# A change to a kernel

A Trainium2 kernel in Tile. Each change is traced through the code before it is run; then its result is given, and at the end why.

## The inputs

From the reference program:

~~~python
D_MODEL = 1024
BATCH = 1
SEQ = 256
DEPTH = 2
N_GROUPS = 4
GROUP_WIDTH = D_MODEL // N_GROUPS
MIX_WIDTH = N_GROUPS * GROUP_WIDTH
HEAD_DIM = 64
GROUP_HEADS = GROUP_WIDTH // HEAD_DIM
N_IN_SLICES = 10
ROPE_THETA = 10000.0
MOBA_BLOCK = 256
MOBA_TOPK = 3
MOBA_QCHUNK = 16
DILATED_CONFIGS = ((128, 1), (512, 4), (2048, 16))
GMLP_CHUNK = 128
GMLP_GROUPS = 4
CONV_WIDTH = 31
D_FF_DENSE = 2816
N_EXPERTS = 8
TOP_K = 2
D_FF_EXPERT = 3584
MOE_ROW_BLOCK = 256
N_DENSE_LAYERS = (DEPTH + 1) // 2
N_MOE_LAYERS = DEPTH // 2
NORM_EPS = 1e-6
NEG_INF = -1e30
ATTN_SCALE = HEAD_DIM ** -0.5
kernel_name = 'hybrid_moba_dilated_gmlp_conformer_moe_block'
~~~

The reference program's inputs, by name, type and shape:

~~~text
x: float32 [1, 256, 1024]
c: float32 [1, 1024]
positions: int32 [1, 256]
ada_w: float32 [2, 1024, 6144]
ada_b: float32 [2, 6144]
mix_pre_g: float32 [2, 1024]
mix_post_g: float32 [2, 1024]
ffn_pre_g: float32 [2, 1024]
ffn_post_g: float32 [2, 1024]
w_in: float32 [2, 1024, 2560]
w_out: float32 [2, 1024, 1024]
group_out_g: float32 [2, 4, 256]
gmlp_ws: float32 [2, 4, 128, 128]
gmlp_b: float32 [2, 4, 128]
conv_w: float32 [2, 31, 256]
conv_b: float32 [2, 256]
conv_ln_g: float32 [2, 256]
conv_ln_b: float32 [2, 256]
ffn_w_gate: float32 [1, 1024, 2816]
ffn_w_up: float32 [1, 1024, 2816]
ffn_w_down: float32 [1, 2816, 1024]
router_w: float32 [1, 1024, 8]
router_b: float32 [1, 8]
moe_w_gate: float32 [1, 8, 1024, 3584]
moe_w_up: float32 [1, 8, 1024, 3584]
moe_w_down: float32 [1, 8, 3584, 1024]
~~~

## The kernel

This version passes the check below. Parts that the changes do not touch are left out, as marked.

~~~python
import math
from contextlib import ExitStack, contextmanager
from functools import partial
import numpy as _np
import concourse.bass as bass
import concourse.tile as tile
from concourse import mybir
from concourse._compat import with_exitstack
F = mybir.dt.float32
FR = mybir.dt.float32r
I32 = mybir.dt.int32
AF = mybir.ActivationFunctionType
OP = mybir.AluOpType
P = 128
D = 1024
S = 256
KC = D // P
NL = 2
EPS = 1e-6
HD = 64
NE = 8
FF = 2816
FE = 3584
CW = 31
UN = 2048
HU = UN // 2
RAW, RAW1, RAW2, RAW4 = 4, 1, 5, 1
HL = 6
HX, OVER = 4, 3
AHEAD = 2
R0, RND, RND2 = 2, 1, 4
ENDM, LATE = 18, 2
CAPS = (P, 64) * 4
NTH = (7, 0, 6, 1, 5, 2, 4, 3)
MAN = {mybir.EngineType.Pool}
SET = MAN | {mybir.EngineType.DVE, mybir.EngineType.Activation}
ALL = SET | {mybir.EngineType.PE}
BIG = 3.0e38
ADA_V = tuple((1, s) for s in (0, 1, 5, 3, 4))
VEC = {}
_o = 0
for _n, _w in (("c", KC), ("ada_b", NL * 6 * KC), ("mix_pre", NL * KC), ("ffn_pre", NL * KC),
               ("mix_post", NL * KC), ("ffn_post", NL * KC), ("group_g", NL * KC),
               ("conv_w", NL * 2 * CW), ("conv_b", NL * 2), ("gmlp_b", NL * 4), ("router", KC * NE),
               ("freq", 32)):
    VEC[_n] = (_o, _w)
    _o += _w
NV = _o
CON, CON2, CON3 = {}, {}, {}
for _c, _l in ((CON, (("ident", P), ("ones", P), ("upper", P), ("iota", P), ("before", NE * NE))),
               (CON2, (("tri", P), ("maskA", S), ("maskB", S))),
               (CON3, (("nth", NE),))):
    _o = 0
    for _n, _w in _l:
        _c[_n] = (_o, _w)
        _o += _w
    _c[None] = _o
NCON, NCON2, NCON3 = CON.pop(None), CON2.pop(None), CON3.pop(None)
ROWS = {}
_o = 0
for _n, _w in (("ln_g", NL * S), ("ln_b", NL * S)):
    ROWS[_n] = (_o, _w)
    _o += _w
NROW = _o
def fr(ap):
    return ap.bitcast(FR)
@with_exitstack
def kernel_body(ctx: ExitStack, tc: tile.TileContext, a: dict):
    nc = tc.nc
    V, A, G, T, SY = nc.vector, nc.scalar, nc.gpsimd, nc.tensor, nc.sync
    const = ctx.enter_context(tc.tile_pool(name="const", bufs=1))
    rawp = ctx.enter_context(tc.tile_pool(name="rawp", bufs=RAW))
    hip = ctx.enter_context(tc.tile_pool(name="hip", bufs=HL))
    lop = ctx.enter_context(tc.tile_pool(name="lop", bufs=HL))
    small = ctx.enter_context(tc.tile_pool(name="small", bufs=3))
    mmp = ctx.enter_context(tc.tile_pool(name="mmp", bufs=4, space=bass.MemoryType.PSUM))
    trp = ctx.enter_context(tc.tile_pool(name="trp", bufs=2, space=bass.MemoryType.PSUM))
    accp = ctx.enter_context(tc.tile_pool(name="accp", bufs=2, space=bass.MemoryType.PSUM))
    sqp = ctx.enter_context(tc.tile_pool(name="sqp", bufs=1))
    hTp = ctx.enter_context(tc.tile_pool(name="hTp", bufs=1))
    early = ExitStack()
    pre = early.enter_context(tc.tile_pool(name="pre", bufs=1))
    rawp1 = early.enter_context(tc.tile_pool(name="rawp1", bufs=RAW1))
    con = const.tile([P, NCON], F, name="con")
    con2 = pre.tile([P, NCON2], F, name="con2")
    vec = pre.tile([P, NV], F, name="vec")
    rows = pre.tile([P, NROW], F, name="rows")
    rbias = const.tile([P, NE], F, name="rbias")
    posi = const.tile([P, 2], I32, name="posi")
    x = const.tile([P, 2, D], F, name="x")
    gw = pre.tile([P, NL, 4, P], F, name="gw")
    half_ = const.tile([P, 4], F, name="half")
    G.memset(half_, -0.5)
    con3 = {}
    def cn(n):
        if n in CON3:
            o, w = CON3[n]
            return con3[0][:, o:o + w]
        o, w = CON[n] if n in CON else CON2[n]
        return (con if n in CON else con2)[:, o:o + w]
    def vc(n, i, w=KC):
        o = VEC[n][0] + i
        return vec[:, o:o + w]
    ident, ones = cn("ident"), cn("ones")
    def mm_t(name):
        return mmp.tile([P, 512], F, name=name, tag="mm")
    def tr_t(name):
        return trp.tile([P, 4, P], F, name=name, tag="tr")
    def acc_t(name):
        return accp.tile([P, 512], F, name=name, tag="acc")
    def raw_tile(pool):
        return pool.tile([P, UN], F, name="raw", tag="raw")
    def where(src):
        return src() if callable(src) else src
    ring = {"slots": [rawp] * RAW + [rawp1] * RAW1, "n": 0, "ready": [], "last": None}
    def slot():
        if ring.get("first"):
            return ring["first"].pop(0)
        ring["n"] += 1
        return ring["slots"][(ring["n"] - 1) % len(ring["slots"])]
    def load(src, pool=None):
        if ring["ready"]:
            return ring["ready"].pop(0)
        pool = pool or slot()
        t = pool() if callable(pool) else raw_tile(pool)
        src = where(src)
        with ExitStack() as s:
            if ring.get("first") and ring["last"]:
                s.enter_context(tc.issue_after(ring["last"].ins))
            ring["last"] = SY.dma_start(t, src)
        return t
    spill = {}
    def part(raw, i, later=None):
        if spill:
            hi, lo = spill["parts"][i]
        else:
            hi = hip.tile([P, HU], F, name="hi", tag="hi")
            lo = lop.tile([P, HU], F, name="lo", tag="lo")
        A.copy(fr(hi), raw[:, i * HU:(i + 1) * HU])
        def low():
            V.tensor_sub(fr(lo), raw[:, i * HU:(i + 1) * HU], hi)
        low() if later is None else later.append(low)
        return hi, lo
    def split(src):
        raw = load(src)
        return [part(raw, i) for i in range(2)]
    region = ExitStack()
    def order(engines):
        region.close()
        region.enter_context(tc.manual_schedule(engines=engines))
    done = []
    @contextmanager
    def behind():
        with ExitStack() as s:
            for ins in done:
                s.enter_context(tc.issue_after(ins.ins))
            yield
    units, whole = [], set()
    ahead = {"half": 0, "raw": None, "parts": {}, "taken": 0}
    def half(later=None):
        u, i = divmod(ahead["half"], 2)
        if u in whole:
            if i == 0:
                ahead["parts"][u] = load(units[u], ahead["whole"])
            ahead["half"] += 1
        elif u < len(units):
            if i == 0:
                ahead["raw"] = load(units[u], ahead.pop(u, None))
            ahead["parts"].setdefault(u, []).append(part(ahead["raw"], i, later))
            ahead["half"] += 1
    def take():
        u = ahead["taken"]
        ahead["taken"] += 1
        return ahead["parts"][u]
    def mms(todo):
        for ps, xh, xl, w, off, n, first, last in todo:
            hi, o = w[off // HU][0], off % HU
            T.matmul(ps, fr(xh), fr(hi[:, o:o + n]), start=first, stop=False)
            T.matmul(ps, fr(xl), fr(hi[:, o:o + n]), start=False, stop=False)
        for ps, xh, xl, w, off, n, first, last in todo:
            lo, o = w[off // HU][1], off % HU
            T.matmul(ps, fr(xh), fr(lo[:, o:o + n]), start=False, stop=last)
    def rsqrt(dst, ms, k, mul, add):
        t = small.tile([P, k], F, name="nt", tag="nt")
        if isinstance(mul, float):
            ins = V.tensor_scalar(t, ms, mul, add, op0=OP.mult, op1=OP.add)
        else:
            ins = V.scalar_tensor_tensor(t, ms, add, mul, op0=OP.add, op1=OP.add)
        G.tensor_tensor(dst, t, half_[:, :k], op=OP.pow)
        return ins
    aside = {"junk": lambda n: pre.tile([P, n], F, name="junk", tag="junk"),
             "diag": lambda shape: pre.tile(shape, F, name="diag", tag="diag", bufs=1),
             "gate": lambda: pre.tile([P, D], F, name="gate", tag="gate")}
    def meansq(dst, src, n, of):
        return A.activation(aside["junk"](n), src, AF.Square, scale=of ** -0.5, accum_out=dst)
    sil = pre.tile([P, KC], F, name="sil")
    sil32 = pre.tile([P, KC, 32], F, name="sil32")
    sc = pre.tile([P, 2, 2, 32], F, name="sc")
    mod = const.tile([P, NL, 6, KC], F, name="mod")
    def silu_c():
        V.tensor_scalar(sil, vc("c", 0), 0.5, None, op0=OP.mult)
        th = small.tile([P, KC], F, name="cth", bufs=1)
        A.activation(th, sil, AF.Tanh)
        V.scalar_tensor_tensor(sil, th, 1.0, sil, op0=OP.add, op1=OP.mult)
        V.tensor_copy(sil32, sil[:, :, None].to_broadcast([P, KC, 32]))
    def angles():
        with tc.tile_pool(name="ang", bufs=1) as angp:
            posf = angp.tile([P, 2], F, name="posf")
            V.tensor_copy(posf, posi)
            ang = angp.tile([P, 2, 32], F, name="ang")
            for b in range(2):
                V.tensor_scalar(ang[:, b, :], vc("freq", 0, 32), posf[:, b:b + 1], None, op0=OP.mult)
            MAGIC = 12582912.0
            C1 = 6.28125
            C2 = float(_np.float32(_np.round((2 * math.pi - C1) * 2 ** 22) / 2 ** 22))
            C3 = float(_np.float32(2 * math.pi - C1 - C2))
            for i, ph in enumerate((0.25, 0.0)):
                k = angp.tile([P, 2, 32], F, name=f"k{i}")
                V.tensor_scalar(k, ang, 1.0 / (2 * math.pi), ph, op0=OP.mult, op1=OP.add)
                V.tensor_scalar(k, k, MAGIC, None, op0=OP.add)
                V.tensor_scalar(k, k, MAGIC, None, op0=OP.subtract)
                r = angp.tile([P, 2, 32], F, name=f"r{i}")
                V.scalar_tensor_tensor(r, k, -C1, ang, op0=OP.mult, op1=OP.add)
                V.scalar_tensor_tensor(r, k, -C2, r, op0=OP.mult, op1=OP.add)
                V.scalar_tensor_tensor(r, k, -C3, r, op0=OP.mult, op1=OP.add)
                if i == 0:
                    V.tensor_scalar(r, r, math.pi / 2, None, op0=OP.add)
                V.tensor_scalar(r, r, 3.14159, -3.14159, op0=OP.min, op1=OP.max)
                A.activation(sc[:, i], r, AF.Sin)
    def ada_done(l, s, k0=0, w=KC):
        m = mod[:, l, s, k0:k0 + w]
        V.tensor_add(m, m, vc("ada_b", (l * 6 + s) * KC + k0, w))
        if s in (1, 4):
            V.scalar_tensor_tensor(m, m, 1.0, vc("mix_pre" if s == 1 else "ffn_pre", l * KC + k0, w),
                                   op0=OP.add, op1=OP.mult)
        elif s in (2, 5):
            V.tensor_mul(m, m, vc("mix_post" if s == 2 else "ffn_post", l * KC))
    def ada_v(l, ss):
        for s in ss:
            for u in range(4):
                raw = load(a["ada_w"][l, s, u])
                for j in range(2):
                    k = 2 * u + j
                    junk = spare["pool"].tile([P, D], F, name="ajunk", tag="ajunk", bufs=1)
                    V.tensor_tensor_reduce(junk, raw[:, j * D:(j + 1) * D], spare["sil"], 1.0, 0.0, OP.mult, OP.add,
                                           accum_out=mod[:, l, s, k:k + 1])
                if u == 3:
                    ada_done(l, s)
                yield
    def ada_first(s, n):
# ... lines 251 to 259 left out
        acc = sqp.tile([P, 512], F, name="afirst", tag="k4", bufs=2)
# ... lines 261 to 269 left out
    def ada_t(l, s, bank):
# ... lines 271 to 279 left out
        acc = sqp.tile([P, D], F, name="arow", tag="k4", bufs=2)
# ... lines 281 to 290 left out
    def to_all(g, row):
        SY.dma_start(g, bass.AP(tensor=row.tensor, offset=row.offset, ap=[[0, P], [1, D]]))
        return g
    dram = ctx.enter_context(tc.tile_pool(name="dram", bufs=1, space=bass.MemoryType.DRAM))
    def gate_row(l, s):
        tp = tr_t("gps").rearrange("p a b -> p (a b)")[:KC, :P]
        T.transpose(tp, mod[:, l, s, :], ident)
        r = pre.tile([KC, P], F, name="grow", tag="grow")
        A.copy(r, tp)
        row = dram.tile([KC, P], F, name=f"gate{l}{s}")
        SY.dma_start(row, r)
        return row
    def prenorm(l, f):
        hT = [hTp.tile([P, KC, S], F, name=f"hT{i}", tag=f"hT{i}") for i in range(2)]
        xn = {}
        def scale(b):
            st = small.tile([P, 4], F, name="pst", tag="pst")
            for n in range(2):
                sq = meansq(st[:, n:n + 1], x[:, b, n * 512:(n + 1) * 512], 512, D)
            rsqrt(st[:, 2:3], st[:, 0:1], 1, st[:, 1:2], EPS)
            xn[b] = sqp.tile([P, D], F, name="xn", tag="k4", bufs=2)
            for g in range(2):
                sl = slice(g * 512, (g + 1) * 512)
                ins = V.tensor_scalar(xn[b][:, sl], x[:, b, sl], st[:, 2:3], None, op0=OP.mult)
            return ins, sq
        def turn(b):
            hf = sqp.tile([P, KC, P], F, name="hfl", tag="k4", bufs=2)
# ... lines 318 to 333 left out
    def firstnorm(l, f):
        hT, _, _ = prenorm(l, f)
        at = {}
        def normed(xT):
            at[0] = xT
            xn = []
            for b in range(2):
                st = small.tile([P, 4], F, name="pst", tag="pst")
# ... lines 342 to 344 left out
                xn.append(sqp.tile([P, D], F, name="xn", tag="k4", bufs=2))
# ... lines 346 to 356 left out
        def scaled(n):
            for k in range(4 * n, 4 * n + 4):
                sc_ = mod[:, l, 3 * f + 1, k:k + 1]
                if k % 2:
                    A.mul(at[0][:, k, :], at[0][:, k, :], sc_)
                else:
                    V.tensor_scalar(at[0][:, k, :], at[0][:, k, :], sc_, None, op0=OP.mult)
        def shifted(n):
            for k in range(2 * n, 2 * n + 2):
                sh_ = mod[:, l, 3 * f, k:k + 1]
                A.activation(fr(hT[0][:, k, :]), at[0][:, k, :], AF.Identity, bias=sh_)
                V.scalar_tensor_tensor(fr(hT[1][:, k, :]), at[0][:, k, :], sh_, hT[0][:, k, :],
                                       op0=OP.add, op1=OP.subtract)
        return hT, normed, scaled, shifted
    def postnorm(b, y, g, beside=lambda: None):
        st = small.tile([P, 4], F, name="qst", tag="qst")
        tt = sqp.tile([P, D], F, name="pnt", tag="k4", bufs=2)
        for n in range(2):
            meansq(st[:, n:n + 1], y[n], 512, D)
            sl = slice((1 - n) * 512, (2 - n) * 512)
            V.tensor_mul(tt[:, sl], y[1 - n], g[:, sl])
        rsqrt(st[:, 2:3], st[:, 0:1], 1, st[:, 1:2], EPS)
        beside()
        for n in range(2):
            sl = slice(n * 512, (n + 1) * 512)
            V.scalar_tensor_tensor(x[:, b, sl], tt[:, sl], st[:, 2:3], x[:, b, sl], op0=OP.mult, op1=OP.add)
# ... lines 383 to 397 left out
        def rest():
            for fn in fill[2:]:
                fn()
# ... lines 401 to 404 left out
    def mixer(l, hT, pending, close, spare, opening=None):
        with ExitStack() as s:
            mp = s.enter_context(tc.tile_pool(name=f"mx{l}", bufs=1))
            m2 = s.enter_context(tc.tile_pool(name=f"mx2{l}", bufs=2))
            at = {}
            if opening:
                xT = mp.tile([P, KC, S], F, name="xT0", tag="mix")
            else:
                at["mix"] = mp.tile([P, 2, D], F, name="mix", tag="mix")
            qk = mp.tile([P, 2, 4, S], F, name="qk", tag="qk")
            qkT = [qk[:, i] for i in range(2)]
            ahead["whole"] = s.enter_context(tc.tile_pool(name=f"wo{l}", bufs=2))
            vs = mp.tile([P, 2, 512], F, name="vs")
            xp = mp.tile([P, 2, CW - 1 + S], F, name="xp")
# ... lines 419 to 422 left out
            def proj(n, b, u, w, mid=()):
                if u == 0:
                    ps[n, b] = mm_t("proj")
                for j in (0, 2):
                    for fn in mid if j else ():
                        fn()
                    mms([(ps[n, b], hT[0][:, 4 * u + jj, b * P:(b + 1) * P], hT[1][:, 4 * u + jj, b * P:(b + 1) * P], w,
                          jj * 512, 512, u + jj == 0, 4 * u + jj == KC - 1) for jj in (j, j + 1)])
            def rope_a(i, b):
                t1 = m2.tile([P, 8, 2, 32], F, name="t1", tag="w5", bufs=3)
                t2 = m2.tile([P, 8, 2, 32], F, name="t2", tag="w5", bufs=3)
                for f, t in enumerate((t1, t2)):
                    V.tensor_tensor(t.rearrange("p h j i -> p (h j) i"),
                                    ps[1 + i, b].rearrange("p (g i) -> p g i", g=16),
                                    sc[:, f, b, None, :].to_broadcast([P, 16, 32]), op=OP.mult)
                r = m2.tile([P, 8, 2, 32], F, name="roped", tag="w5", bufs=3)
                for j in range(2):
                    V.tensor_tensor(r[:, :, j, :], t1[:, :, j, :], t2[:, :, 1 - j, :], op=OP.add if j else OP.subtract)
                at["rope", i, b] = r
            def rope_b(i, b):
                tp = tr_t("qkp")
                rf = at["rope", i, b].rearrange("p h j i -> p (h j i)")
                for k in range(4):
                    T.transpose(tp[:, k, :], rf[:, k * P:(k + 1) * P], ident)
                A.copy(qkT[i][:, :, b * P:(b + 1) * P], tp)
            def cin_a(b):
                tg = m2.tile([P, S], F, name="tg", tag="w2", bufs=4)
                A.activation(tg, ps[0, b][:, S:], AF.Tanh, scale=0.5)
                at["gl", b] = m2.tile([P, S], F, name="gl", tag="w2", bufs=4)
                V.scalar_tensor_tensor(at["gl", b], tg, 1.0, ps[0, b][:, :S], op0=OP.add, op1=OP.mult)
            def cin_b(b):
                tp = tr_t("glp")
                for h in range(2):
                    T.transpose(tp[:, h, :], at["gl", b][:, h * P:(h + 1) * P], ident)
                A.activation(xp[:, :, CW - 1 + b * P:CW - 1 + (b + 1) * P], tp[:, :2, :], AF.Copy, scale=0.5)
            cy = [mp.tile([P, S], F, name=f"cy{h}") for h in range(2)]
            def taps():
                for t in range(CW):
                    for h in range(2):
                        w = vec[:, VEC["conv_w"][0] + (l * 2 + h) * CW + t:][:, :1]
                        src = xp[:, h, t:t + S]
                        if t == 0:
                            V.tensor_scalar(cy[h], src, w, vc("conv_b", l * 2 + h, 1), op0=OP.mult, op1=OP.add)
                        else:
                            V.scalar_tensor_tensor(cy[h], src, w, cy[h], op0=OP.mult, op1=OP.add)
                        yield
            def cout_a(b):
                if b == 0:
                    at["cst"] = mp.tile([P, 2, 6], F, name="cst")
                    at["cmv"] = mp.tile([P, 2, 2], F, name="cmv")
                    at["crs"] = mp.tile([P, 2], F, name="crs")
# ... lines 474 to 480 left out
                z = m2.tile([P, S], F, name="cz", tag="w2", bufs=4)
# ... lines 482 to 485 left out
                tz = m2.tile([P, S], F, name="tz", tag="w2", bufs=4)
                A.activation(tz, z, AF.Tanh)
                V.scalar_tensor_tensor(at["mix"][:, b, 3 * S:], tz, 1.0, z, op0=OP.add, op1=OP.mult)
            def vcopy(b):
                A.copy(vs[:, b, :], ps[4, b])
            def score(i, b, hs):
                nk = (b + 1) * P
                mask = cn("maskB" if i else "maskA")[:, S - nk:]
                if hs[0] == 0:
                    at["nm", i, b] = small.tile([P, 4], F, name="nm", tag="nm")
                    at["den", i, b] = small.tile([P, 8], F, name="den", tag="den", bufs=4)
                    at["pr", i, b] = mp.tile([P, 4, nk], F, name="pr", tag=f"pr{b}")
                nm, den, pr = at["nm", i, b], at["den", i, b], at["pr", i, b]
                for h in hs:
# ... lines 500 to 503 left out
                    s_ = m2.tile([P, S], F, name="s_", tag="w2", bufs=4)
# ... lines 505 to 508 left out
            def probs(i, b):
                pr = at["pr", i, b]
                pt = at["pt", i, b] = m2.tile([P, 4 * (b + 1), P], F, name="pt", tag=f"pt{b}", bufs=1)
                for g in range(b + 1):
                    tp = tr_t("ptp")
                    for j in range(4):
                        h, kb = divmod(4 * g + j, b + 1)
                        T.transpose(tp[:, j, :], pr[:, h, kb * P:(kb + 1) * P], ident)
                    A.copy(pt[:, 4 * g:4 * g + 4, :], tp)
            def values(i, b):
                pt, den = at["pt", i, b], at["den", i, b]
                o = acc_t("o")
                for h in range(4):
                    for kb in range(b + 1):
                        T.matmul(o[:, h * HD:(h + 1) * HD], pt[:, h * (b + 1) + kb, :],
                                 vs[:, kb, i * S + h * HD:i * S + (h + 1) * HD], start=kb == 0, stop=kb == b)
                V.reciprocal(den[:, 4:], den[:, :4])
                V.tensor_mul(at["mix"][:, b, i * S:(i + 1) * S].rearrange("p (h d) -> p h d", h=4),
                             o[:, :S].rearrange("p (h d) -> p h d", h=4),
                             den[:, 4:, None].to_broadcast([P, 4, HD]))
            def gmlp_a(b):
                if b == 0:
                    at["gst"] = mp.tile([P, 2, 6], F, name="gst")
                    at["gmv"] = mp.tile([P, 2, 2], F, name="gmv")
                    at["grs"] = mp.tile([P, 2], F, name="grs")
                    at["gel"] = mp.tile([P, 2, 512], F, name="gel")
                st, mv, rs, gel = at["gst"], at["gmv"], at["grs"], at["gel"]
                p = ps[3, b]
                sq = m2.tile([P, 512], F, name="gsq", tag="w5", bufs=3)
# ... lines 538 to 544 left out
            def gmlp_b(b):
                mv, rs, gel = at["gmv"], at["grs"], at["gel"]
                vn = m2.tile([P, S], F, name="vn", tag="w2", bufs=4)
# ... lines 548 to 552 left out
                zb = m2.tile([P, S], F, name="zb", tag="w2", bufs=4)
# ... lines 554 to 558 left out
            def group_a(g, b):
                st = small.tile([P, 2], F, name="mst", tag="mst")
                m = at["mix"][:, b, g * S:(g + 1) * S]
                meansq(st[:, 0:1], m, S, S)
                rsqrt(st[:, 1:2], st[:, 0:1], 1, 1.0, EPS)
                V.tensor_scalar(m, m, st[:, 1:2], None, op0=OP.mult)
            def group_b(g, b):
                m = at["mix"][:, b, g * S:(g + 1) * S]
                if not mT:
                    mT[0] = mp.tile([P, KC, S], F, name="mT", tag="qk")
                tp = tr_t("mxp")
                for k in range(2):
                    T.transpose(tp[:, k, :], m[:, k * P:(k + 1) * P], ident)
                for k in range(2):
                    kk = 2 * g + k
                    A.activation(mT[0][:, kk, b * P:(b + 1) * P], tp[:, k, :], AF.Copy,
                                 scale=vc("group_g", l * KC + kk, 1))
            acc = {}
            def out_proj(g, b, w, first, last, mid={}):
                if first:
                    acc[b] = [mm_t("wo2") for _ in range(2)]
                for k in range(2):
                    mid.get(k, lambda: None)()
                    for n in range(2):
                        T.matmul(acc[b][n], mT[0][:, 2 * g + k, b * P:(b + 1) * P],
                                 w[:, k * D + n * 512:k * D + n * 512 + 512], start=first and k == 0, stop=last and k == 1)
            conv = taps()
            def tap(n):
                for _ in range(n):
                    next(conv, None)
            gt = {}
            def gate_a():
                gt[0] = gate_row(l, 2)
            def gate_b():
                gt[0] = to_all(aside["gate"](), gt[0])
# ... lines 594 to 616 left out
            def slot(j):
                for fn, *args in side.get(j, []):
                    fn(*args)
                with ExitStack() as first:
                    if j < 4:
                        first.enter_context(behind())
                    for fn in spare.get(j, []):
                        fn()
                    if j not in ((1, 2, 3) if opening else (24, 25)):
                        half()
            w = {}
            for j, (n, b, u) in enumerate(order0 if opening else order1):
# ... lines 629 to 632 left out
                if j == (3 if opening else 1):
                    pending()
                    if opening:
                        at["mix"] = mp.tile([P, 2, D], F, name="mix", tag="mix")
# ... lines 637 to 642 left out
            def last(b, mid={}):
                if b == 0:
                    slot(24)
                out_proj(2, b, w0, False, False, mid)
                if b == 0:
                    slot(25)
                out_proj(3, b, w1, False, True, {k - 2: fn for k, fn in mid.items()})
            return close(last, lambda b: acc[b], lambda: gt[0])
    def dense(l, hT, pending, close, spare):
        with ExitStack() as s:
            fp = s.enter_context(tc.tile_pool(name="ffn", bufs=1))
            f2 = spare["pool"] = s.enter_context(tc.tile_pool(name="ffn2", bufs=2))
            aT = [fp.tile([P, FF // P, S], F, name=f"aT{i}") for i in range(2)]
# ... lines 656 to 658 left out
            spare["sil"] = fp.tile([P, D], F, name="silr")
            def slot():
                j = pos["j"]
                pos["j"] += 1
                for fn, *args in later.pop(j, []):
                    fn(*args)
                with ExitStack() as first:
                    if j < 4:
                        first.enter_context(behind())
                    for fn in spare.get(j, []):
                        fn()
                    half()
            def soon(d, *fn):
                later.setdefault(pos["j"] + d, []).append(fn)
# ... lines 673 to 687 left out
            def silu(i, n, b, p):
                res[i, b] = f2.tile([P, 512], F, name="g_", tag="g_", bufs=4)
                A.activation(res[i, b][:, :n], p[:, :n], AF.Silu)
            def times(i, n, b, p):
                V.tensor_mul(res[i, b][:, :n], res[i, b][:, :n], p[:, :n])
            def turned(i, n, b):
                tp = tr_t("atp")
                for k in range(n // P):
                    T.transpose(tp[:, k, :], res[i, b][:, k * P:(k + 1) * P], ident)
                sl = (slice(None), slice(4 * i, 4 * i + n // P), slice(b * P, (b + 1) * P))
                A.copy(fr(aT[0][sl]), tp[:, :n // P, :])
                V.tensor_sub(fr(aT[1][sl]), tp[:, :n // P, :], aT[0][sl])
# ... lines 700 to 721 left out
            def dn(u, b, w):
                for j in range(2):
                    k = 2 * u + j
                    sl = (slice(None), k, slice(b * P, (b + 1) * P))
                    mms([(acc[b][n], aT[0][sl], aT[1][sl], w, j * D + n * 512, 512, k == 0, k == FF // P - 1)
                         for n in range(2)])
# ... lines 728 to 733 left out
            def last(b):
                for u in range(2):
                    if b == 0:
                        slot()
                    dn(nu - 2 + u, b, wl[u])
            return close(last, lambda b: acc[b], lambda: spare["gate"])
    lg = const.tile([P, 2, NE], F, name="lg")
    rx = const.tile([P, 2], F, name="rx")
    above = const.tile([P, 2, NE], F, name="above")
    sel = const.tile([P, 2, NE], F, name="sel")
    srx = const.tile([P, 2, NE], F, name="srx")
    rank = const.tile([P, 2, NE], F, name="rank")
    wr = const.tile([P, KC, NE], F, name="wr")
    psr = {}
    def warm(n):
        for _ in range(n):
            T.matmul(psr["warm"], ident, con[:, :512], start=True, stop=True)
    def router(l):
        ws = pre.tile([P, KC, NE], F, name="ws")
        cs = pre.tile([P, NE], F, name="cs")
        w = vc("router", 0, KC * NE).rearrange("p (k e) -> p k e", k=KC)
        V.tensor_tensor(wr, w, mod[:, l, 4, :, None].to_broadcast([P, KC, NE]), op=OP.mult)
        V.tensor_tensor(ws, w, mod[:, l, 3, :, None].to_broadcast([P, KC, NE]), op=OP.mult)
        V.tensor_reduce(cs, ws.rearrange("p k e -> p e k"), axis=mybir.AxisListType.X, op=OP.add)
        cp = tr_t("cps").rearrange("p a b -> p (a b)")
        T.matmul(cp[:, :NE], ones, cs, start=True, stop=True)
        V.tensor_add(rbias, rbias, cp[:, :NE])
        psr["xt"] = hTp.tile([P, KC, S], F, name="xt", tag="hT1")
    def turnx(b):
        st = small.tile([P, 4], F, name="rst", tag="pst")
        ps = [tr_t("rps") for _ in range(2)]
        def turned():
            for g in range(2):
                for k in range(4):
                    T.transpose(ps[g][:, k, :], x[:, b, (4 * g + k) * P:(4 * g + k + 1) * P], ident)
        def square(g):
            meansq(st[:, g:g + 1], x[:, b, g * 512:(g + 1) * 512], 512, D)
        def copied(g, copy):
            copy(psr["xt"][:, 4 * g:4 * g + 4, b * P:(b + 1) * P], ps[g])
        def factor():
            rsqrt(rx[:, b:b + 1], st[:, 0:1], 1, st[:, 1:2], EPS)
        return turned, square, copied, factor
    def logits(b):
        if b == 0:
            psr["lg"] = acc_t("logits")
        p = psr["lg"][:, b * NE:(b + 1) * NE]
        for k in range(KC):
            T.matmul(p, psr["xt"][:, k, b * P:(b + 1) * P], wr[:, k, :], start=k == 0, stop=k == KC - 1)
        psr[b] = p
# ... lines 783 to 788 left out
        V.tensor_tensor(ge, ge, cn("before").rearrange("p (e f) -> p e f", e=NE), op=OP.is_ge)
# ... lines 790 to 798 left out
    def ranks(b):
        V.tensor_copy(rank[:, b], psr["rank"][:, b * NE:(b + 1) * NE])
# ... lines 801 to 822 left out
    def moe(l):
        with ExitStack() as s:
            ep = s.enter_context(tc.tile_pool(name="moe", bufs=1))
            e2 = s.enter_context(tc.tile_pool(name="moe2", bufs=2))
            rp = s.enter_context(tc.tile_pool(name="route", bufs=1))
            pools = ("yp", 1), ("htp", 2), ("xp", 1), ("rawp3", 1), ("rawp4", RAW4), ("rawp2", RAW2), ("rawp5", 1)
            yp, htp, xp, rawp3, rawp4, rawp2, rawp5 = [
                s.enter_context(tc.tile_pool(name=n, bufs=k, reuse_waits="tile")) for n, k in pools]
            turns = [rawp] * R0 + [rawp2] * RAW2 + [rawp] * (RAW - R0 - 1) + [rawp4] * RAW4 + [rawp3, rawp, rawp5]
            some = [htp] * 2 + [lambda: xp.tile([P, UN], F, name="raw", tag="hT2")]
            first = turns + [yp] + some + [lambda: hTp.tile([P, UN], F, name="raw", tag="hT1")]
            ring.update(n=0, slots=turns, first=first + (turns + [yp] + some) * RND + (turns + some) * RND2)
            gax = ep.tile([P, 2, NE], F, name="gax")
            cnt = ep.tile([P, 1 + 2 * NE], I32, name="cnt")
            con3[0] = ep.tile([P, NCON3], F, name="con3")
            SY.dma_start(con3[0], a["con3"])
            at = ep.tile([P, 6, NE], F, name="at")
            beyond = ep.tile([P, 2, NE], F, name="beyond")
            m = rp.tile([P, 2], F, name="m")
            count, nth = above[:, 0], above[:, 1]
            aside["diag"] = lambda shape: e2.tile(shape, F, name="diag", tag="diag", bufs=1)
            def halves(b, n):
                if not ht:
                    ht.extend(htp.tile([P, 2, D], F, name=f"ht{i}", tag="raw") for i in range(2))
                sl = slice(n * 512, (n + 1) * 512)
                A.activation(fr(ht[0][:, b, sl]), x[:, b, sl], AF.Copy, scale=rx[:, b:b + 1])
                V.scalar_tensor_tensor(fr(ht[1][:, b, sl]), x[:, b, sl], rx[:, b:b + 1], ht[0][:, b, sl],
                                       op0=OP.mult, op1=OP.subtract)
            X = mybir.AxisListType.X
            bc = [P, NE, NE]
            def places():
                room = sqp.tile([P, D], F, name="places", tag="k4", bufs=2)
# ... lines 855 to 876 left out
            def weights():
                room = sqp.tile([P, D], F, name="places", tag="k4", bufs=2)
# ... lines 879 to 896 left out
            def rest():
                room = sqp.tile([P, D], F, name="places", tag="k4", bufs=2)
                key, cap = [room[:, 8 * i:8 * i + 8] for i in range(2)]
                V.tensor_scalar(cap, nth, NE / 2 - 0.5, 64.0, op0=OP.is_gt, op1=OP.mult)
                V.tensor_scalar(cap, cap, 64.0, None, op0=OP.add)
                V.tensor_tensor(key, count, cap, op=OP.subtract)
                V.tensor_scalar(key, key, float(S), None, op0=OP.add)
                V.tensor_copy(cnt[:, 1 + NE:], key)
                V.tensor_reduce(m[:, 0:1], key, axis=X, op=OP.max)
                V.tensor_copy(cnt[:, 0:1], m[:, 0:1])
                V.tensor_tensor(beyond, rank, cap[:, None, :].to_broadcast([P, 2, NE]), op=OP.subtract)
# ... lines 908 to 955 left out
            def space(name, k, bufs):
                return spill[name] if name in spill else e2.tile([P, k, P], F, name=name, tag=name, bufs=bufs)
            def dispatch(es, base):
                first = base or es[0] < HX
                J = len(es)
                K = 4 // J
                def plain(e):
                    return not base and CAPS[e] < P
                def weight(b, e):
                    if base:
                        return gax[:, b, e:e + 1]
                    return at[:, (4 if first else 2) + b, e:e + 1]
# ... lines 968 to 975 left out
                for j, e in enumerate(es):
                    t = 0 if base else e % 2 if e < HX else j and 2 - (e - HX) // 2 % 2
                    xe.append((xp if t == 2 else hTp).tile([P, 2, KC, P], F, name="xT", tag=f"hT{t}"))
                def onehot(b):
# ... lines 980 to 992 left out
                def gather(tp, q, b):
                    for k in range(K):
                        sl = slice((K * q + k) * P, (K * q + k + 1) * P)
                        for i in range(1 if first else 2):
                            T.matmul(tp[:, k * J:(k + 1) * J, :], x[:, b, sl] if first else fr(ht[i][:, b, sl]), oh_[:, b],
                                     start=k == i == b == 0, stop=k == K - 1 and i == (not first) and b == 1)
                def modulate(tp, q, engine):
                    fl = sqp.tile([P, 4, P], F, name="fl", tag="k4", bufs=2)
                    for k in range(K):
                        sc_, sh_ = mod[:, l, 4, K * q + k:K * q + k + 1], mod[:, l, 3, K * q + k:K * q + k + 1]
                        sl = slice(k * J, (k + 1) * J)
                        if engine is V:
                            V.tensor_scalar(fl[:, sl, :], tp[:, sl, :], sc_, sh_, op0=OP.mult, op1=OP.add)
                        else:
                            A.activation(fl[:, sl, :], tp[:, sl, :], AF.Identity, scale=sc_, bias=sh_)
                    return fl
                def parts(fl, q):
                    for j in range(J):
                        f = fl.rearrange("p (k j) c -> p k j c", j=J)[:, :, j, :]
                        if plain(es[j]):
                            A.copy(xe[j][:, 0, K * q:K * q + K, :64], f[:, :, :64])
                            continue
                        h_ = xe[j][:, 0, K * q:K * q + K, :]
                        A.copy(fr(h_), f)
                        V.tensor_sub(fr(xe[j][:, 1, K * q:K * q + K, :]), f, h_)
                def part(q):
                    tp = tr_t("xTp")
                    for b in range(2):
                        gather(tp, q, b)
                    parts(modulate(tp, q, A), q)
# ... lines 1023 to 1042 left out
                def back(j):
                    e = es[j]
                    tp = tr_t("ohp")
                    for b in range(2):
                        T.transpose(tp[:, b, :], oh[:, b, j, :], ident)
                    for b in range(2):
                        T.matmul(tp[:, 2, :1], oh[:, b, j, :], weight(b, e), start=b == 0,
                                 stop=b == 1)
                    ohT[j] = space("dispT", 2, 2)
                    gs[j] = e2.tile([P, 1], F, name="gs", tag="gs2" if base else "gs")
                    V.tensor_scalar(fr(ohT[j]), tp[:, :2, :], 0.0, None, op0=OP.is_gt)
                    V.tensor_copy(gs[j], tp[:, 2, :1])
                steps = [lambda: (onehot(0), onehot(1))] + [partial(part, q) for q in range(KC // K)]
                return xe, ohT, gs, steps, back, first_one
            def weigh(acc, gs, eo, n):
                A.activation(fr(eo[0][:, n, :]), acc[n], AF.Copy, scale=gs)
                V.scalar_tensor_tensor(fr(eo[1][:, n, :]), acc[n], gs, eo[0][:, n, :], op0=OP.mult, op1=OP.subtract)
            def scatter(acc, ohT, gs, fresh):
                if len(acc) == 1:
                    eo = [sqp.tile([P, 2, 512], F, name="eo", tag="k4", bufs=2)]
                    eo = [eo[0][:, j:j + 1] for j in range(2)]
                else:
                    eo = [sqp.tile([P, 2, 512], F, name=f"eo{j}", tag="k4", bufs=2) for j in range(2)]
                def add(b):
                    for n in range(2):
# ... lines 1068 to 1074 left out
                        if fresh and b == n == 0:
                            y.append(yp.tile([P, 2, D], F, name="y", tag="raw"))
# ... lines 1077 to 1082 left out
            def finish(acc, ohT, gs):
                eo = sqp.tile([P, 2, 512], F, name="eo", tag="k4", bufs=2)
# ... lines 1085 to 1087 left out
                st = [small.tile([P, 4], F, name="qst", tag="qst") for _ in range(2)]
                sls = [slice(n * 512, (n + 1) * 512) for n in range(2)]
                def add(n):
                    for b in range(2):
                        sl = slice(64 * n, 64 * n + 64)
                        for j in range(2):
                            T.matmul(last[b][n], fr(ohT[sl, b, :]), fr(eo[j][sl, 0, :]), start=False, stop=j == 1)
                def square(b, n):
                    meansq(st[b][:, n:n + 1], last[b][n], 512, D)
                def times(b, n):
                    V.tensor_mul(tt[b][:, sls[n]], last[b][n], gt[0][:, sls[n]])
                def out(b, n):
                    V.scalar_tensor_tensor(x[:, b, sls[n]], tt[b][:, sls[n]], st[b][:, 2:3], x[:, b, sls[n]],
                                           op0=OP.mult, op1=OP.add)
                    SY.dma_start(a["out"][b * P:(b + 1) * P, sls[n]], x[:, b, sls[n]])
# ... lines 1103 to 1115 left out
            def experts(base):
                NT = FE // 512
# ... lines 1118 to 1121 left out
                def unit(name, p, u, *m):
                    def src():
                        if p not in number:
                            number[p] = nc.values_load(
                                cnt[0:1, 1 + p:2 + p], engines=[mybir.EngineType.SP], min_val=0, max_val=NE - 1,
                                skip_runtime_bounds_check_because="the number of an expert")
                        return a[name][(*m, bass.ds(number[p], 1), u)].rearrange("o p n -> (o p) n")
                    return src
                def step(src, use, follow=(), plain=False):
                    steps.append((src, use, list(follow), plain))
                def start(*es):
                    xe, ohT, gs, todo, back, first_one = dispatch(es, base)
                    for j, e in enumerate(es):
                        st["disp"][e] = xe[j], lambda j=j: (ohT[j], gs[j]), partial(back, j)
                    return todo + [st["disp"][es[0]][2]], first_one
                def up(e, i, m, u, h):
                    def use(w):
                        xe = st["disp"][e][0]
                        if u == 0:
                            h[m] = spill["mm"][m] if base else mm_t("egu")
                        for j in (0, 2):
                            mms([(h[m], xe[:, 0, 4 * u + jj, :], xe[:, 1, 4 * u + jj, :], w, jj * 512, 512,
                                  u + jj == 0, 4 * u + jj == KC - 1) for jj in (j, j + 1)])
                    return use
                def up_plain(e, i, m, u, h):
                    def use(w):
                        xe = st["disp"][e][0]
                        if u == 0:
                            h[m] = mm_t("egu")
                        for j in range(4):
                            for n in range(2):
                                T.matmul(h[m][64 * n:64 * n + 64, :256], xe[:, 0, 4 * u + j, :64],
                                         w[:, j * 512 + n * 256:j * 512 + n * 256 + 256], start=u == j == 0,
                                         stop=4 * u + j == KC - 1, tile_position=(0, 64 * n))
                    return use
                def silu(h):
                    if base:
                        h["act"] = sqp.tile([P, D], F, name="act", tag="k4", bufs=2)[:, :512]
                    else:
                        h["act"] = e2.tile([P, 512], F, name="act", tag="act", bufs=1)
                    h["act"] = h["act"][:, :h["n"]]
                    A.activation(h["act"], h[0][:, :h["n"]], AF.Silu)
                def times(h):
                    V.tensor_mul(h["act"], h["act"], h[1][:, :h["n"]])
                def turn(h):
                    tp = tr_t("etp")
                    for k in range(h["n"] // P):
                        T.transpose(tp[:, k, :], h["act"][:, k * P:(k + 1) * P], ident)
                    if h.get("end") and h["n"] == 512:
                        t = free()
                        h["aT"] = [t[:, j * 512:(j + 1) * 512].rearrange("p (k c) -> p k c", k=4) for j in range(2)]
                    else:
                        h["aT"] = [space(f"eT{j}", 4, 1) for j in range(2 if h["n"] == 512 else 1)]
                    h["tp"] = tp
                def part(h):
                    if h["n"] < 512:
                        A.copy(h["aT"][0][:, :2, :], h["tp"][:, :2, :])
                        return
                    A.copy(fr(h["aT"][0]), h["tp"])
                    V.tensor_sub(fr(h["aT"][1]), h["tp"], h["aT"][0])
                def down(e, i, u, h):
                    def use(w):
                        if i == u == 0:
                            st["acc"][e] = spill["mm"][2:] if base else [acc_t("eacc") for _ in range(2)]
                        aT = h["aT"]
                        js = [(j, n) for j in range(2) for n in range(2)]
                        for t in range(2):
                            mms([(st["acc"][e][n], aT[0][:, 2 * u + j, :], aT[1][:, 2 * u + j, :], w, j * D + n * 512,
                                  512, i == u == j == 0, 4 * i + 2 * u + j == FE // P - 1)
                                 for j, n in js[2 * t:2 * t + 2]])
                    return use
                def down_plain(e, i, u, h):
                    def use(w):
                        if i == u == 0:
                            st["acc"][e] = [acc_t("eacc")]
                        for j in range(2):
                            for n in range(2):
                                T.matmul(st["acc"][e][0][64 * n:64 * n + 64, :], h["aT"][0][:, j, 64 * u:64 * u + 64],
                                         w[:, j * D + n * 512:j * D + n * 512 + 512], start=i == u == j == 0,
                                         stop=4 * i + 2 * u + j == FE // P - 1, tile_position=(0, 64 * n))
                    return use
                def spread(e):
                    for fn in scatter(st["acc"][e], *st["disp"][e][1](), e == base == 0):
                        yield fn()
# ... lines 1206 to 1226 left out
                for n in range(len(tiles) + 1):
                    if n < len(tiles):
# ... lines 1229 to 1232 left out
                        for m in range(2):
                            for u in range(2):
# ... lines 1235 to 1238 left out
                                step(unit("moe_gu", e, 2 * i + u, m), (up_plain if small_ else up)(e, i, m, u, h), follow,
                                     small_)
                        if e == HX - 1 and i < 4:
                            steps[-3][2].append((1, partial(halves, i // 2, i % 2)))
                        if i == NT - 3 and e != NE - 1:
                            d = {}
                            s0 = steps[-4][2]
                            if e + 1 < HX or (e + 1 - HX) % 2 == 0:
                                es = [e + 1] if e + 1 < HX else [e + 1, e + 2]
                                s0.append((1, lambda d=d, es=es: d.update(todo=start(*es)[0])))
                                for t in range(2 + 2 * len(es)):
# ... lines 1250 to 1252 left out
                    if n:
                        e, i = tiles[n - 1]
                        for u in range(2):
# ... lines 1256 to 1261 left out
                            step(unit("moe_dn", e, 2 * i + u), (down_plain if small_ else down)(e, i, u, hs[n - 1]), follow,
                                 small_)
                        if (e, i) == (OVER, 0):
                            cut = len(steps)
                steps[-10][2].insert(0, (1, lambda: sums(0)))
                steps[-5][2].insert(0, (2, lambda: sums(1)))
                steps[-30][2].insert(0, (1, ending))
                def begin():
                    todo, first_one = start(0)
                    first_one()
                    steps[0][2].extend([(1, weights), (2, todo[-1]), (3, rest)])
# ... lines 1273 to 1275 left out
            def overflow(srcs):
# ... lines 1277 to 1289 left out
                spill["parts"] = [(hip.tile([P, HU], F, name="hi", tag="hi"),
                                   lop.tile([P, HU], F, name="lo", tag="lo")) for _ in range(2)]
# ... lines 1292 to 1297 left out
            def free():
                return raw_tile(slot())
            def sums(b):
                last.append([mm_t("end") for _ in range(2)])
                for n in range(2):
                    T.matmul(last[b][n], ident, y[0][:, b, n * 512:(n + 1) * 512], start=True, stop=False)
            def ending():
                t = free()
                aside["junk"] = lambda n: t[:, D:D + n]
                gt.append(to_all(t[:, :D], aside["last"]))
# ... lines 1308 to 1310 left out
    def outs(l):
        whole.update(range(len(units), len(units) + 4))
        units.extend(a["w_out"][l, g] for g in range(4))
# ... lines 1314 to 1319 left out
    def step(g):
        return lambda: next(g, None)
    def chain(*gs):
        for g in gs:
            yield from g
# ... lines 1325 to 1359 left out
    def later():
        SY.dma_start(con2, a["con2"])
        SY.dma_start(con[:, P:], a["con"][:, P:])
        SY.dma_start(gw, a["gmlp_w"])
        SY.dma_start(rows, bass.AP(tensor=a["rows"].tensor, offset=a["rows"].offset, ap=[[0, P], [1, NROW]]))
        SY.dma_start(rbias, bass.AP(tensor=a["router_b"].tensor, offset=a["router_b"].offset, ap=[[0, P], [1, NE]]))
        G.tensor_tensor(gw, gw, cn("tri")[:, None, None, :].to_broadcast([P, NL, 4, P]), op=OP.mult)
    def opened():
        low = []
        half(low)
        shifted(2)
        low.pop()()
        shifted(3)
        half()
        order(MAN)
# ... lines 1375 to 1390 left out
    def gate():
        spare["gate"] = to_all(aside["gate"](), gate_row(0, 5))
        aside["last"] = gate_row(1, 5)
    def silr():
        A.activation(spare["sil"], to_all(spare["sil"], a["c"]), AF.Silu)
# ... lines 1396 to 1464 left out
def kernel(**inputs):
# ... lines 1466 to 1471 left out
    for name, v in _layout(inputs).items():
        arrays[f"in_{name}_dram"] = v
        aps[name] = nc.dram_tensor(f"in_{name}_dram", v.shape, _mybir.dt.from_np(v.dtype), kind="ExternalInput").ap()
    aps["out"] = nc.dram_tensor("out_0_dram", (S, D), _mybir.dt.float32, kind="ExternalOutput").ap()
# ... lines 1476 to 1480 left out
~~~

## The check

Each version is built for the chip and then run in the instruction-level simulator with its race detector on. The run must end, and the outputs must be finite and agree with the reference within bounds. A version can fail by a data race, a semaphore race, a deadlock, NaN or inf, wrong values, a read of memory that it has not written, or a refusal by the build. The simulator fills memory that was never written with NaN and refuses most reads of bytes that still belong to an earlier tile. Tile gives a tile its slot at its first write; tiles of one tag take their slots in the order in which the code first writes them, while other ready work may be reordered; a deadlock over slots is found when the kernel is built. The race detector takes semaphore waits and drains, with what follows from them, as order. Queue order serves between TensorE's matmuls and transposes, except in the row-tile case below; on another engine it does not order a compute instruction's write after an earlier compute instruction's read, whatever the distance. It also counts as data races, when nothing orders them, two engines on one PSUM bank and 32-partition quadrant, reads included; two matmuls from different row tiles of one tiling mode into one bank and quadrant; and two Pool instructions in which different Q7 cores both read or both write the same 16 partitions, the cores being counted from each operand's start partition. A wait on an engine's compute instruction covers its earlier compute instructions. Most reads of SBUF or PSUM bytes last written under another tensor's name are refused, padding included.

## Change 1, to the kernel above

~~~diff
--- before.py
+++ after.py
@@ -26,9 +26,9 @@
 HU = UN // 2
 RAW, RAW1, RAW2, RAW4 = 4, 1, 5, 1
 HL = 6
-HX, OVER = 4, 3
+HX, OVER = 2, 3
 AHEAD = 2
-R0, RND, RND2 = 2, 1, 4
+R0, RND, RND2 = 2, 1, 2
 ENDM, LATE = 18, 2
 CAPS = (P, 64) * 4
 NTH = (7, 0, 6, 1, 5, 2, 4, 3)
~~~

### Trace

1. The diff's one hunk has two edits. `HX` 4 → 2 touches `first`, tag choice `t` for `xT` (hT0, hT1, hT2), the site of `halves`, and how experts are grouped in `start`. `RND2` 4 → 2 touches only `ring["first"]`, the sequence of pools that weight loads draw from. `OVER` and `R0, RND` keep their values.

2. Grouping. `if e + 1 < HX or (e + 1 - HX) % 2 == 0` with HX=2 gives, after expert 0, [1]; at e=1, (2-2)%2=0 gives [2,3]; e=2 gives nothing; e=3 gives [4,5]; e=5 gives [6,7]. All eight experts are dispatched once. Each pair has CAPS (128, 64), as the former pairs [4,5] and [6,7] had; J=2 gives K=2, and `tp[:, k * J:(k + 1) * J, :]` stays inside 4x128 columns, one bank.

3. Tags. For e<2, t = e%2: hT0, hT1. For a pair's second member, `j and 2 - (e - HX) // 2 % 2`: e=3 gives 2 (xp), e=5 gives 2-1=1 (hT1), e=7 gives 2 (xp). The first member takes hT0. The xp slot is shared by experts 3 and 7; expert 3 is finished well before [6,7] is dispatched during expert 5. This place closes.

4. Who writes `ht` before its first read? Pair [2,3] has es[0]=2, so `first` is False and `gather` reads `ht[i][:, b, sl]`. The writes come from `if e == HX - 1 and i < 4`, now expert 1, i=0..3. The dispatch sits at e=1, i=NT-3=4, later. All four quarters (b, n) are written before it. No unwritten read arises.

5. Load sequence. `turns` = 2 rawp + 5 rawp2 + 1 rawp + 1 rawp4 + rawp3, rawp, rawp5 = 12. `some` = htp, htp, xp = 3. `first` begins with 12+1+3+1 = 17 (htp at 13, 14; xp 15; hT1 16). The RND round adds 16 (17..32: yp 29, htp 30, 31, xp 32). Each RND2 round adds 15. Before: four rounds, ending at 92, last htp loads 90 and 91. After: two rounds, 33..47 and 48..62, with htp at 45, 46, 60, 61 and xp at 47, 62.

6. Step numbers. Expert loop n=0 makes 4 steps; each later n but the last makes 4 gate/up steps and 2 down steps. Taking `tiles` as experts in order with 7 pieces each, which `e, i = tiles[n - 1]` and `i == NT - 3` fit, tile (1,0) is n=7 and its gate/up steps are 4+36=40..43. `steps[-3]` is step 41, and `halves(0, 0)` follows it with delay 1. Formerly tile (3,0) was n=21, steps 124..127, with `halves` at 125.

7. Question: do all raw loads in htp precede `ht` in the code's write order? `ht{i}` carries `tag="raw"` in htp, bufs 2, so both slots go to `ht` at the first `halves`. Before: last htp load 91 against step 125, a clear margin. After: loads 60 and 61 against about step 42. The prior loads 45 and 46 are also later unless loads are written several steps ahead.

8. How far ahead are loads written? `pipeline` is partly left out. `AHEAD` is 2, and hi/lo has `HL = 6` halves, three units. In `half`, the load is written directly beside its `part`. DMA may run early, but tiles of a tag take slots in the order of writing. The other special loads fit a short lead: hT1 at load 16 precedes expert 1's dispatch at step 28 and yp at 29 precedes y at about 46. A lead of about 18 steps would be needed for load 60 to be written before step 42; nothing printed suggests that.

9. Follow load 60. Both htp slots hold `ht[0]` and `ht[1]`. These are read by `gather` for [2,3] at about step 64 on, for [4,5] in expert 3, and for [6,7] in expert 5, i=4, about step 4+38*6=232. Load 60 needs one slot released, hence the last of those matmuls. Those TensorE matmuls stand behind the matmuls of step 60, which need load 60's weights. The cycle is load 60 → release of `ht` → later gather → step 60 → load 60. If some loads were preloaded through `ready`, load 60 would serve a still later step, which does not help.

10. The xp load 62 serves step 62, and expert 3's `xT` is first written after step 64, so that tag order is just kept. The weight loads in yp and hT1 are untouched. No new engine, operand shape or PSUM pattern appears, and the pool sizes do not change.

11. Forecast: `halves` moved forward by 84 steps while the raw loads in htp shrank by only 30. The slot cycle on htp stands on every schedule with a short load lead, and the build should find it as a deadlock. The remaining doubt is the unseen load lead in `pipeline`.

Verdict before the run: it deadlocks (chance of passing: 8 in 100).

### Result

The version deadlocked.

~~~text
DeadlockException: Deadlock detected!
Tile raw_5291 (needed by I-5292, InstDMACopy from kernel.py::130) is waiting for a slot of tag 'raw' (without tag= or offset=, a tile's tag is its name) of pool 'htp' (bufs=2); all of that tag's slots are held by ht0_5274, ht1_5275.
If the tiles on a line above must be live at the same time, raise bufs= for their tag or give some of them another tag.
  line 1476, in kernel: with _tile.TileContext(nc) as tc:
~~~

## Trying a fix

Steps 7 and 9 found it: `ht0_5274` and `ht1_5275` hold both `htp` slots, and `raw_5291` waits. Its nearby number makes load 45 or 46 likely, not 60. `RND2 = 2` still schedules them after `halves`; even 1 would. Zero ends `htp` loads at 31.

~~~diff
--- before.py
+++ after.py
@@ -29,5 +29,5 @@
 HX, OVER = 2, 3
 AHEAD = 2
-R0, RND, RND2 = 2, 1, 2
+R0, RND, RND2 = 2, 1, 0
 ENDM, LATE = 18, 2
 CAPS = (P, 64) * 4
~~~

With no second kind of round, loads 30 and 31 are the last in `htp`, before `halves` near step 42, and 32 is the last in `xp`. `first` shrinks from the passing 93 entries to 33; 60 is five whole cycles of the 12 `turns`, so later draws, `free` included, should keep their pools. The doubt is the unprinted placing of `back` and the overflow cut, where pair [2, 3] may now hold tiles across it. Chance of passing: 72 in 100.

The patched version passed the check.

The run confirms that two fewer rounds remove the deadlock with `HX` 2 kept; the patched version was not run on a chip. It cures the fault rather than adding order. Given up are the change's two remaining `RND2` rounds, and with them the later weight buffers in `htp` and `xp`. That one round would also fail was not run and rests on the unprinted load lead. The doubt about `back` and the cut brought no failure.

## Why change 1 failed

The rule comes from the stated slot order and the message: tiles of one tag take slots in the order written, and a slot returns only after its tile's last use. Here those last uses, later `gather` matmuls, are written behind the ones that need the waiting weights. The message shows only the held slots; that TensorE keeps this written order there is inferred, since no call of `order` for this part is printed. With `HX` 4 and `RND2` 4 the order protected these lines: the last `htp` load, 91, came before step 125.

On a chip. The build stops while the instructions are being ordered, so no program exists and nothing reaches a chip.

The trace in hindsight. Steps 7 and 9 decided it. Step 9 follows "Load 60" as the blocked one, but the message's numbers point to load 45 or 46, likely 45, the first `htp` load after step 41, which step 7 named only in passing. Step 8 says "expert 1's dispatch at step 28"; tile (0,4) is n=4, whose gate/up steps are 22 to 25, so the value is 22. Load 16 still precedes it. On the lead in the left-out `pipeline`, the deadlock shows that it was too short to write every `htp` load before `ht`. The order of `tiles` rested on partly unseen lines.

To carry over. When a change moves the first write of long-lived tiles that share a tag with streamed loads, list every load drawn from that pool against the new step, and look first at the earliest one written after it.
